# A change to a kernel

A Trainium2 kernel in Tile. Each change is traced through the code before it is run; then its result is given, and at the end why.

## The inputs

From the reference program:

~~~python
D_MODEL = 1024
BATCH = 1
SEQ = 256
DEPTH = 2
DEC_BATCH = 8
DEC_SEQ = 1
PAST_LEN = 2048
PAGE_SIZE = 128
MIX_DIM = D_MODEL
DN_DIM = MIX_DIM // 2
POOL_DIM = MIX_DIM - DN_DIM
DN_HEADS = 4
DN_HEAD_DIM = DN_DIM // DN_HEADS
QKV_DIM = 3 * DN_DIM
CONV_W = 4
CHUNK = 64
POOL_WINDOWS = (2, 4, 8, 16)
POOL_GROUPS = len(POOL_WINDOWS)
POOL_GROUP_DIM = POOL_DIM // POOL_GROUPS
POOL_BUF = max(POOL_WINDOWS) - 1
D_FF = 2816
IN_DIM = QKV_DIM + DN_DIM + 2 * DN_HEADS + POOL_DIM
DN_ALPHA = (2.0 * DEPTH) ** 0.25
DN_BETA = (8.0 * DEPTH) ** -0.25
LN_EPS = 1e-5
RMS_EPS = 1e-6
L2_EPS = 1e-6
kernel_name = "hymba_gdn_pool_macaron_deepnorm_step"
_drawn_inputs = setup_inputs
def setup_inputs(seed: int = 0) -> dict:
    key = jax.random.key(seed)
    ks = iter(jax.random.split(key, 40))
    f32 = jnp.float32
    nrm = lambda shape, scale: jax.random.normal(next(ks), shape, f32) * scale
    inp = {}
    inp['x_prompt'] = nrm((BATCH, SEQ, D_MODEL), 1.0)
    inp['x_sample'] = nrm((DEC_BATCH, DEC_SEQ, D_MODEL), 1.0)
    inp['state_delta'] = nrm((DEPTH, DEC_BATCH, DN_HEADS, DN_HEAD_DIM, DN_HEAD_DIM), 0.05)
    inp['state_conv'] = nrm((DEPTH, DEC_BATCH, CONV_W - 1, QKV_DIM), 1.0)
    inp['state_pool'] = nrm((DEPTH, DEC_BATCH, POOL_BUF, POOL_DIM), 1.0)
    inp['ln1_g'] = 1.0 + nrm((DEPTH, D_MODEL), 0.02)
    inp['ln1_b'] = nrm((DEPTH, D_MODEL), 0.02)
    inp['ffn1_w_gate'] = nrm((DEPTH, D_MODEL, D_FF), D_MODEL ** -0.5)
    inp['ffn1_w_up'] = nrm((DEPTH, D_MODEL, D_FF), D_MODEL ** -0.5)
    inp['ffn1_w_down'] = nrm((DEPTH, D_FF, D_MODEL), DN_BETA * D_FF ** -0.5)
    inp['w_in'] = nrm((DEPTH, D_MODEL, IN_DIM), D_MODEL ** -0.5)
    inp['conv_w'] = nrm((DEPTH, CONV_W, QKV_DIM), CONV_W ** -0.5)
    inp['a_log'] = jnp.log(jax.random.uniform(next(ks), (DEPTH, DN_HEADS), f32, 1.0, 16.0))
    dt = jnp.exp(jax.random.uniform(next(ks), (DEPTH, DN_HEADS), f32, math.log(1e-3), math.log(1e-1)))
    inp['dt_bias'] = dt + jnp.log(-jnp.expm1(-dt))
    inp['onorm_g'] = 1.0 + nrm((DEPTH, DN_HEAD_DIM), 0.02)
    inp['pool_w'] = nrm((DEPTH, POOL_GROUPS, POOL_GROUP_DIM, POOL_GROUP_DIM), POOL_GROUP_DIM ** -0.5)
    inp['pool_scale'] = 1.0 + nrm((DEPTH, POOL_DIM), 0.05)
    inp['w_out'] = nrm((DEPTH, MIX_DIM, D_MODEL), DN_BETA * MIX_DIM ** -0.5)
    inp['ln2_g'] = 1.0 + nrm((DEPTH, D_MODEL), 0.02)
    inp['ln2_b'] = nrm((DEPTH, D_MODEL), 0.02)
    inp['ffn2_w_gate'] = nrm((DEPTH, D_MODEL, D_FF), D_MODEL ** -0.5)
    inp['ffn2_w_up'] = nrm((DEPTH, D_MODEL, D_FF), D_MODEL ** -0.5)
    inp['ffn2_w_down'] = nrm((DEPTH, D_FF, D_MODEL), DN_BETA * D_FF ** -0.5)
    inp['ln3_g'] = 1.0 + nrm((DEPTH, D_MODEL), 0.02)
    inp['ln3_b'] = nrm((DEPTH, D_MODEL), 0.02)
    return inp
def setup_inputs(seed=0):
    import zlib
    import numpy as np
    out = dict(_drawn_inputs(seed))
    spreads = {}
    factors = {'onorm_g': 21.853, 'pool_scale': 3.8}
    for name, (base, spread) in spreads.items():
        noise = np.random.default_rng([zlib.crc32(name.encode()), seed]).standard_normal(out[name].shape)
        drawn = base * np.exp(spread * noise) if base else spread * noise
        out[name] = __import__('jax').numpy.asarray(drawn.astype(out[name].dtype))
    for name, factor in factors.items():
        out[name] = (out[name] * factor).astype(out[name].dtype)
    return out
~~~

## The kernel

This version passes the check below. Parts that the changes do not touch are left out, as marked.

~~~python
from contextlib import ExitStack, nullcontext
import numpy as np
import concourse.bass as bass
import concourse.tile as tile
from concourse import mybir
from concourse._compat import with_exitstack
F32 = mybir.dt.float32
F32R = mybir.dt.float32r
AF = mybir.ActivationFunctionType
ALU = mybir.AluOpType
AX = mybir.AxisListType
PSUM = bass.MemoryType.PSUM
P = 128
D = 1024
KD = D // P
SEQ = 256
NB = 8
T = SEQ + NB
# ... lines 19 to 26 left out
EXT = 15 + SEQ + 16 * NB
NLEV = 7
WB = 3
XB = 3
SB = 3
C_ID = 0
C_M1024 = 128
C_LE = 256
# ... lines 35 to 44 stand in the diff
S_ON = S_PS + 4
S_AL = S_ON + 1
S_DT = S_AL + 4
NSM = S_DT + 4
def constants():
    c = np.zeros((P, NCST), np.float32)
    i = np.arange(P)
    c[:, C_ID:C_ID + P] = np.eye(P)
    c[:, C_M1024:C_M1024 + P] = 1.0 / 1024.0
# ... lines 54 to 60 stand in the diff
            j = j[:, 0].reshape(-1)
            m = (i[:, None] // 2 == j[None, :] // 2) & (i[:, None] % 2 == 1)
        else:
            j = j[:, 1].reshape(-1)
            m = (i[:, None] // (2 * z) == j[None, :] // (2 * z)) & (i[:, None] % (2 * z) < z)
        c[:, C_NEG + lv * 64:C_NEG + (lv + 1) * 64] = -1.0 * m
    for g in range(4):
        w = 2 << g
        c[:, C_INV + 16 * g:C_INV + 16 * g + 16] = 1.0 / np.minimum(w, np.arange(16) + 1)
# ... lines 70 to 75 stand in the diff
    nc = tc.nc
    cpool = ctx.enter_context(tc.tile_pool(name="cpool", bufs=1))
    wpool = ctx.enter_context(tc.tile_pool(name="wpool", bufs=1))
    lpool = ctx.enter_context(tc.tile_pool(name="lpool", bufs=1))
    psm = ctx.enter_context(tc.tile_pool(name="psm", bufs=4, space=PSUM))
    psa = ctx.enter_context(tc.tile_pool(name="psa", bufs=4, space=PSUM))
    ctx.enter_context(tc.manual_schedule(engines={mybir.EngineType.PE}))
    cst = cpool.tile([P, NCST], F32, name="cst")
# ... lines 84 to 87 left out
    RH = cpool.tile([P, KD, T + 2], F32R, name="RH")
    RL = cpool.tile([P, KD, T + 2], F32R, name="RL")
# ... lines 90 to 93 left out
    def ident(n=P):
        return cst[:n, C_ID:C_ID + n]
    def behind(ins):
        return nullcontext() if ins is None else tc.issue_after(ins.ins)
    def tables(name):
        tc.keep_in_program_order(nc.scalar.preload_act_table_set(name))
    def rsqrt(r, v, t):
# ... lines 101 to 103 left out
        nc.vector.scalar_tensor_tensor(t, t, -0.5, r, ALU.mult, ALU.mult)
        nc.vector.scalar_tensor_tensor(r, t, 1.5, r, ALU.add, ALU.mult)
    def split(hi, lo, src):
        ins = nc.scalar.activation(hi, src, AF.Copy)
        nc.vector.tensor_sub(lo, src, hi.bitcast(F32))
        return ins
# ... lines 110 to 116 stand in the diff
                if self.pos == len(self.units):
                    return
                src, extra, pool_lo = self.units[self.pos]
                self.pos += 1
                raw = wpool.tile([P, 2, KD, P], F32, name="wraw", tag="wraw", bufs=3)
# ... lines 122 to 128 left out
                elif self.pos == 2:
# ... lines 130 to 133 left out
                for i in range(2):
                    x = extra + i if extra is not None and extra + i < XB else None
                    if x is not None:
                        hi = self.xp.tile([P, KD, P], F32R, name=f"xhi{x}")
                        lo = self.xp.tile([P, KD, P], F32R, name=f"xlo{x}")
                    else:
                        hi = wpool.tile([P, KD, P], F32R, name="whi", tag="whi", bufs=WB)
                        lo = wpool.tile([P, KD, P], F32R, name="wlo", tag="wlo", bufs=WB)
                    for a0, a1 in cuts:
                        h, r = hi[:, a0:a1], raw[:, i, a0:a1]
                        with behind(self.after_hi):
                            self.last_hi = nc.scalar.activation(h, r, AF.Copy)
                        if i in pool_lo:
                            nc.gpsimd.tensor_sub(lo[:, a0:a1], r, h.bitcast(F32))
                        else:
# ... lines 149 to 155 stand in the diff
                    self.ready.append((hi, lo))
        def flush(self, after):
            for low in self.deferred:
                low(after)
            self.deferred.clear()
# ... lines 161 to 164 left out
        def ahead(self, n):
            while len(self.ready) < n and self.pos < len(self.units):
# ... lines 167 to 177 left out
    W = Weights(units)
    def mm3(ps, w, k, xh, xl, first, last):
        hi, lo = w
        nc.tensor.matmul(ps, hi[:, k, :], xh, start=first, stop=False)
        nc.tensor.matmul(ps, hi[:, k, :], xl, start=False, stop=False)
        nc.tensor.matmul(ps, lo[:, k, :], xh, start=False, stop=last)
# ... lines 184 to 188 left out
    class Norm:
# ... lines 190 to 199 left out
        def columns(self):
            gv, bv = (sm[:, self.l, c:c + 8] for c in (self.c, self.c + 8))
            nc.scalar.activation(RH[:, :, T], gv, AF.Copy, scale=-1.0)
            nc.scalar.activation(RH[:, :, T + 1], bv, AF.Copy)
            nc.vector.scalar_tensor_tensor(RL[:, :, T], gv, -1.0, RH[:, :, T].bitcast(F32), ALU.mult, ALU.subtract)
            nc.vector.tensor_sub(RL[:, :, T + 1], bv, RH[:, :, T + 1].bitcast(F32))
        def shifted(self, m, eng2):
            y = X[:, m, :]
            sq = lpool.tile([P, T], F32, name="sq", tag="sq", bufs=4)
# ... lines 209 to 216 stand in the diff
                nc.gpsimd.tensor_add(self.acc1, X[:, 0, :], y)
                eng2.tensor_add(self.acc2, self.sq0, sq)
            elif m < KD - 1 or self.fold:
                nc.gpsimd.tensor_add(self.acc1, self.acc1, y)
                (eng2 if m < KD - 1 else nc.vector).tensor_add(self.acc2, self.acc2, sq)
            else:
                self.last = sq
        def set_shift(self, p, scale):
            self.shift = lpool.tile([P, T], F32, name="shift", tag="shift")
            nc.scalar.activation(self.shift, p, AF.Copy, scale=scale)
        def add_scaled(self, m, ps, scale):
# ... lines 228 to 232 left out
            nc.vector.scalar_tensor_tensor(y, y, scale, ps, ALU.mult, ALU.add)
# ... lines 234 to 238 left out
        def shift4(self):
            p = psa.tile([P, T], F32, name="pss", tag="ax")
            nc.tensor.matmul(p, cst[:, C_M1024:C_M1024 + P], self.s4, start=True, stop=True)
# ... lines 242 to 247 left out
        def before(self, m, scale):
            if m >= 4:
                nc.vector.scalar_tensor_tensor(X[:, m, :], X[:, m, :], scale, self.shift, ALU.mult, ALU.subtract)
        def centre(self):
            p = psa.tile([P, T], F32, name="psh", tag="ax")
# ... lines 253 to 259 left out
        def add(self, m, ps):
            if m == 0:
                self.columns()
            with tc.high_priority():
                nc.vector.tensor_add(X[:, m, :], ps, X[:, m, :])
                self.shifted(m, nc.vector)
        def stats(self):
            ones = cst[:, C_M1024:C_M1024 + P]
            p1 = psa.tile([P, T], F32, name="ps1", tag="ax")
            p2 = psa.tile([P, T], F32, name="ps2", tag="ax")
            nc.tensor.matmul(p1, ones, self.acc1, start=True, stop=self.fold)
            nc.tensor.matmul(p2, ones, self.acc2, start=True, stop=self.fold)
            if not self.fold:
                nc.tensor.matmul(p1, ones, X[:, KD - 1, :], start=False, stop=True)
                nc.tensor.matmul(p2, ones, self.last, start=False, stop=True)
# ... lines 275 to 277 left out
            nc.scalar.activation(self.dmu, p1, AF.Copy)
            var = lpool.tile([P, T], F32, name="var", tag="shift")
            self.var_op = nc.vector.scalar_tensor_tensor(var, p2, self.eps, m2, ALU.add, ALU.subtract)
            self.rstd = lpool.tile([P, T], F32, name="rstd", tag="rstd")
            with tc.high_priority():
                rsqrt(self.rstd, var, lpool.tile([P, T], F32, name="lnv", tag="s4"))
        def normalise(self):
# ... lines 285 to 287 left out
            for m in range(KD):
                y, h = X[:, m, :], HH[:, m, :]
                nc.vector.scalar_tensor_tensor(y, y, self.g(m), self.rstd, ALU.mult, ALU.mult)
                if m in self.on_pool:
                    nc.scalar.activation(y, y, AF.Identity, bias=self.b(m))
                    nc.scalar.activation(h, y, AF.Copy)
                    nc.gpsimd.tensor_sub(HL[:, m, :], y, h.bitcast(F32))
                else:
                    nc.scalar.activation(h, y, AF.Identity, bias=self.b(m))
                    nc.vector.scalar_tensor_tensor(HL[:, m, :], y, self.b(m), h.bitcast(F32), ALU.add, ALU.subtract)
# ... lines 298 to 301 left out
        def output(self, out):
# ... lines 303 to 306 left out
            for m in (0, 1, 2, 6, 3, 7, 4, 5):
# ... lines 308 to 312 left out
                else:
                    nc.vector.scalar_tensor_tensor(y, y, self.g(m), self.rstd, ALU.mult, ALU.mult)
                    if m > 3:
                        nc.vector.tensor_scalar(y, y, self.b(m), None, ALU.add)
# ... lines 317 to 321 left out
        def raw_product(self, w, nm):
            ps = psm.tile([P, T + 2], F32, name="p" + nm, tag="mm")
            for k in range(KD):
                mm3(ps, w, k, RH[:, k, :], RL[:, k, :], k == 0, k == KD - 1)
            return ps
        def settle(self, ps):
            c = lpool.tile([P, 2], F32, name="fc", tag="fc", bufs=4)
            nc.scalar.activation(c, ps[:, T:T + 2], AF.Copy)
            y = lpool.tile([P, T], F32, name="fa", tag="fa", bufs=2)
            nc.vector.scalar_tensor_tensor(y, self.dmu, c[:, 0:1], ps[:, 0:T], ALU.mult, ALU.add)
            nc.vector.tensor_mul(y, y, self.rstd)
            return y, c[:, 1:2]
    def ffn(src, norm, xnext):
        with tc.tile_pool(name="fp", bufs=1, reuse_waits="tile") as fp:
            gh = [fp.tile([P, T], F32R, name=f"gh{m}") for m in range(KF)]
            gl = [fp.tile([P, T], F32R, name=f"gl{m}") for m in range(KF)]
            def gate(m, y, bias, u, ubias):
# ... lines 339 to 344 left out
                else:
                    nc.scalar.activation(sg, y, AF.Silu, bias=bias)
                    nc.vector.scalar_tensor_tensor(gt, u, ubias, sg, ALU.add, ALU.mult)
                split(gh[m], gl[m], gt)
            first = 0
            if src is not None:
                g0 = src.raw_product(W.get(), "g")
                src.stats()
                W.after, W.after_hi = src.var_op, src.rh_op
# ... lines 354 to 363 left out
            for m in range(first, KF):
                W.ahead(4)
                W.after = W.after_hi = None
# ... lines 367 to 373 left out
            for m in range(KD):
                W.ahead(6 if m > 5 and xnext else 4)
                if m > 4:
                    norm.before(m, 2.0 * ALPHA)
                ps = psm.tile([P, T], F32, name="pd", tag="mm")
                for k in range(KF):
# ... lines 380 to 383 left out
                    if m == 4 and k == 10:
                        norm.shift4()
                        norm.before(m, 2.0 * ALPHA)
                norm.add_scaled(m, ps, 2.0 * ALPHA)
    def mixer(l, src, norm, xstack):
        with tc.tile_pool(name="mp", bufs=1, reuse_waits="tile") as mp:
            cw = lambda j, i: sm[:, l, S_CW + 4 * j + i:S_CW + 4 * j + i + 1]
            sc = lambda name, tag=None: mp.tile([P, 3, H], F32, name=name, tag=tag or name)
            scT = mp.tile([P, 12, 3, NB], F32, name="scT")
# ... lines 393 to 397 left out
            pre = mp.tile([P, 12, NB], F32, name="pre")
            ptmp = mp.tile([P, 12, NB], F32, name="ptmp")
            cwv = sm[:, l, S_CW:S_CW + 48].rearrange("p (j i) -> p j i", i=4)
            tap = lambda i: cwv[:, :, i:i + 1].to_broadcast([P, 12, NB])
# ... lines 402 to 408 left out
            def conv(y, j):
                c = ct[j] = mp.tile([P, T], F32, name=f"c{j}", tag=f"c{j}")[:, 0:SEQ]
                nc.scalar.activation(c, y[:, 0:SEQ], AF.Copy, scale=cw(j, 3))
                nc.scalar.activation(stg[:, j, :], y[:, SEQ - 3:T], AF.Copy)
                for d in (1, 2, 3):
                    nc.vector.scalar_tensor_tensor(c[:, d:SEQ], y[:, 0:SEQ - d], cw(j, 3 - d), c[:, d:SEQ],
                                                   ALU.mult, ALU.add)
# ... lines 416 to 428 left out
            nc.scalar.activation(wb[:, :, 0:8], wba, AF.Copy)
# ... lines 430 to 443 left out
            mp2 = m2stack.enter_context(tc.tile_pool(name="mp2", bufs=1, side="right", reuse_waits="tile"))
# ... lines 445 to 448 left out
            def v_tile(j, after):
                W.defer = j == 3
                W.ahead(2)
                W.defer = False
# ... lines 453 to 456 left out
            mh = [None] * 4 + [RH[:, k, 0:T] for k in range(4)]
            ml = [None] * 4 + [RL[:, k, 0:T] for k in range(4)]
            def p_tile(g):
# ... lines 460 to 464 left out
                nc.scalar.activation(ext[:, 15:15 + SEQ], ps[:, 0:SEQ], AF.Copy)
                smp = ext[:, 15 + SEQ:].rearrange("p (b i) -> p b i", i=16)
                nc.scalar.activation(smp[:, :, 15], ps[:, SEQ:], AF.Copy)
                nc.scalar.dma_start(out=a["o_ptail"][l, g], in_=ext[:, SEQ:])
                cur, lo = ext, 0
                for s in range(g + 1):
                    nx = mp.tile([P, EXT], F32, name="wsum", tag="wsum", bufs=2)
                    d = 1 << s
                    nc.gpsimd.tensor_add(nx[:, lo + d:], cur[:, lo + d:], cur[:, lo:EXT - d])
                    cur, lo = nx, lo + d
                pend[g] = ext, smp, cur
            def p_map(g):
                ext, smp, cur = pend[g]
# ... lines 478 to 484 stand in the diff
                                                   ALU.mult, ALU.subtract)
                    nc.vector.tensor_mul(dm[:, 0:16], cur[:, 15:31], cst[:, C_INV + 16 * g:C_INV + 16 * g + 16])
                    nc.vector.tensor_sub(dm[:, 0:16], dm[:, 0:16], ext[:, 15:31])
                py = psa.tile([P, T], F32, name="py", tag="ax")
                nc.tensor.matmul(py, pw[:, g, :], dm, start=True, stop=True)
                yp = mp.tile([P, T], F32, name="yp", tag="tmp", bufs=4)
                nc.scalar.activation(yp, py, AF.Copy, scale=sm[:, l, S_PS + g:S_PS + g + 1])
                split(mh[4 + g], ml[4 + g], yp)
            q_tile(0)
            pba = psa.tile([P, T], F32, name="pba", tag="ax")
# ... lines 495 to 499 left out
            with tc.high_priority():
                nc.scalar.activation(bar[:, :T], pba[32:40], AF.Copy)
# ... lines 502 to 506 left out
            pbt = psa.tile([P, 3, 8], F32, name="pbt", tag="ax")
            for t in range(3):
                nc.tensor.transpose(pbt[:, t, :], bar[:, t * P:(t + 1) * P], ident(8))
            with tc.high_priority():
# ... lines 511 to 516 left out
                dtb = sm[:, l, S_DT:S_DT + 4].unsqueeze(1).to_broadcast([P, 3, H])
                nc.vector.tensor_add(xa, bat[:, :, 4:8], dtb)
                nc.vector.scalar_tensor_tensor(e_, xa, -1.0, xa, ALU.mult, ALU.max)
# ... lines 520 to 527 left out
                for n in (13, 11, 9, 7, 5, 3):
                    nc.vector.scalar_tensor_tensor(p_, p_, 1.0 / n, y_, ALU.add, ALU.mult)
                nc.vector.scalar_tensor_tensor(p_, p_, 1.0, s_, ALU.add, ALU.mult)
                nc.vector.tensor_scalar_max(xa, xa, 0.0)
                nc.vector.scalar_tensor_tensor(xa, p_, 2.0, xa, ALU.mult, ALU.add)
                gg = sc("gg")
                nc.vector.tensor_mul(gg, xa, nega.unsqueeze(1).to_broadcast([P, 3, H]))
# ... lines 535 to 537 left out
                nc.scalar.activation(gp[:, 0].bitcast(F32R), gg[:, 0:2, :], AF.Copy)
                nc.vector.tensor_sub(gp[:, 1], gg[:, 0:2, :], gp[:, 0])
                ad = mp.tile([NB, 2, H, NB], F32, name="ad")
                as_ = mp.tile([NB, H], F32, name="as_")
                nc.scalar.activation(as_, gg[:NB, 2, :], AF.Exp)
                for i, v in ((0, as_), (1, beta[:NB, 2, :])):
                    nc.vector.tensor_mul(ad[:, i], v.unsqueeze(2).to_broadcast([NB, H, NB]),
                                         ident(NB).unsqueeze(1).to_broadcast([NB, H, NB]))
# ... lines 546 to 554 left out
            lemask = cst[:, C_LE:C_LE + P].unsqueeze(1).to_broadcast([P, H, P])
            with tc.high_priority():
                for t in range(2):
                    for i in range(2):
                        gm = gms[t, i] = mp2.tile([P, H, P], F32R, name="gm", tag=f"{'TU'[t]}{i}")
                        nc.vector.tensor_mul(gm, lemask, gp[:, i, t, :].unsqueeze(2).to_broadcast([P, H, P]))
            for j, (t, msk) in enumerate(((0, gto[:, 1]), (1, gto[:, 0]), (1, gto[:, 1]))):
                pd = psa.tile([P, H, P], F32, name="pdiff", tag="ax")
# ... lines 563 to 568 left out
            nc.gpsimd.tensor_mul(DT[:, :, P:2 * P], DT[:, :, P:2 * P], DT[:, :, P - 1:P].to_broadcast([P, H, P]))
# ... lines 570 to 574 left out
            ssa = mp.tile([P, 2 * H + 2 * H * NB], F32, name="ssa")
# ... lines 576 to 578 left out
            ke = [mp2.tile([P, H, P], F32, name=f"ke{b}") for b in range(2)]
            def sumsq(tiles, dst, keep, t):
                p = psa.tile([P, H, P], F32, name="psq", tag="ax")
                for h in range(H):
                    nc.tensor.transpose(p[:, h, :], tiles[h][:, t * P:(t + 1) * P], ident())
                sq = mp2.tile([P, H, P], F32, name="sq5", tag=f"sq{t}")
                nc.scalar.activation(sq, p, AF.Square)
                if keep is not None:
                    nc.scalar.activation(keep[t], p, AF.Copy)
                nc.vector.tensor_reduce(dst[:, t], sq, AX.X, ALU.add)
# ... lines 589 to 595 left out
            with tc.high_priority():
# ... lines 597 to 599 left out
            norm.centre()
            def scores(dst, rhs, h):
                p1 = psa.tile([P, 3 * P], F32, name="psc", tag="ax")
                nc.tensor.matmul(p1[:, 0:256], ck[h][:, 0:P], rhs, start=True, stop=True)
                nc.tensor.matmul(p1[:, 256:384], ck[h][:, P:2 * P], rhs[:, P:SEQ], start=True, stop=True)
                for i, sl in enumerate((slice(0, 256), slice(256, 384))):
                    nc.vector.scalar_tensor_tensor(dst[:, h, sl], p1[:, sl], wsc[:, i, h:h + 1], DT[:, h, sl],
                                                   ALU.mult, ALU.mult)
            MT = mp.tile([P, H, 3 * P], F32, name="MT")
            for h in range(H):
                with tc.high_priority():
# ... lines 611 to 613 left out
            def run(steps):
                for f in steps:
                    f()
            dec = mp.tile([P, 12, NB], F32, name="dec")
            dsq = mp.tile([P, 12, NB], F32, name="dsq")
# ... lines 619 to 646 left out
            HB = H * NB
            Ss = [None] * H
            dtile = lambda nm, n=HB: mp.tile([P, n], F32, name=nm)
            hb = lambda t: t.rearrange("p (h b) -> p h b", b=NB)
            flat = lambda t: t.rearrange("p h b -> p (h b)")
            dk, dq, dv_ = (flat(dec[:, i:i + 4]) for i in (0, 4, 8))
            ab, qk, us, o8 = dtile("ab", 2 * HB), dtile("qk"), dtile("us"), dtile("o8")
# ... lines 654 to 656 left out
            def s_load(h):
                S = Ss[h] = (mp.tile([P, NB, P], F32, name="S", tag="S", bufs=SB) if h else
                             mp2.tile([P, NB, P], F32, name="S0"))
                nc.sync.dma_start(out=S, in_=a["sdelta"][l, h])
            def decode_sums():
                nc.vector.tensor_copy(kq.rearrange("p (h c) -> p h c", h=H)[:, :, 0:2 * NB]
                                      .rearrange("p h (i b) -> p h i b", i=2),
                                      dec[:, 0:8].rearrange("p (i h) b -> p h i b", i=2))
                pa = psa.tile([P, 2 * HB], F32, name="pa", tag="ax")
                nc.tensor.matmul(pa, cst[:NB, C_ONE:C_ONE + P], ad, start=True, stop=True)
                nc.vector.tensor_copy(ab, pa)
                p = psa.tile([P, 3 * HB], F32, name="pds", tag="ax")
                nc.tensor.matmul(p, cst[:, C_ONE:C_ONE + P], dsq, start=True, stop=True)
# ... lines 670 to 673 left out
            def s_read(x):
                p = psa.tile([2 * HB, 4, P], F32, name="psk", tag="ax")
# ... lines 676 to 679 left out
                def last():
                    reads((2, 3))
                    for b in range(4):
                        own = cst[0:2 * HB, C_DG + 4 * x + b:C_DG + 4 * x + b + 1]
                        if x + b == 0:
                            nc.vector.tensor_scalar(skt, p[:, b, :], own, None, ALU.mult)
                        else:
                            nc.vector.scalar_tensor_tensor(skt, p[:, b, :], own, skt, ALU.mult, ALU.add)
                    for h in range(H):
                        s = Ss[h][:, 4 * x:4 * x + 4, :]
                        nc.gpsimd.tensor_mul(s, s, ab[:, h * NB + 4 * x:h * NB + 4 * x + 4].unsqueeze(2)
                                             .to_broadcast([P, 4, P]))
                return lambda: reads((0, 1)), last
            def s_turn():
                p = psa.tile([P, 2 * HB], F32, name="pskt", tag="ax")
                nc.tensor.transpose(p, skt, ident(2 * HB))
# ... lines 696 to 698 left out
            ust = mp.tile([P, P], F32R, name="ust")
            def stack(i, src_, dst):
                pt = parts[i].rearrange("p (h r b) -> p h r b", h=H, b=NB)
                hi = pt[:, :, 0:2, :] if i == 0 else pt[:, :, 0:3:2, :]
                nc.scalar.activation(hi.bitcast(F32R), hb(src_).unsqueeze(2).to_broadcast([P, H, 2, NB]), AF.Copy)
                nc.gpsimd.tensor_sub(pt[:, :, 2 - i, :], hb(src_), pt[:, :, 0, :])
                p = psa.tile([P, P], F32, name="pst", tag="ax")
                nc.tensor.transpose(p, parts[i], ident())
                nc.scalar.activation(dst, p, AF.Copy)
# ... lines 708 to 712 left out
            def decode_u():
                nc.gpsimd.tensor_mul(us, ab[:, 0:HB], rk8)
                nc.gpsimd.tensor_mul(us, us, sk[:, 0:HB])
                nc.gpsimd.tensor_sub(us, dv_, us)
                nc.gpsimd.tensor_mul(us, us, rk8)
                nc.gpsimd.tensor_mul(us, us, ab[:, HB:])
                nc.gpsimd.tensor_mul(o8, ab[:, 0:HB], sk[:, HB:])
                nc.gpsimd.tensor_mul(qk, qk, us)
                nc.gpsimd.tensor_add(o8, o8, qk)
            vt = [mp2.tile([P, H, P], F32, name=f"vt{b}") for b in range(2)]
            def v_turn(t):
                p = psa.tile([P, H, P], F32, name="pvt", tag="ax")
                for h in range(H):
                    nc.tensor.transpose(p[:, h, :], cv[h][:, t * P:(t + 1) * P], ident())
                nc.vector.tensor_mul(vt[t], p, irk[:, t, :].unsqueeze(2).to_broadcast([P, H, P]))
            def s_prep(h):
                R = (RH, RL)[h % 2]
                nc.gpsimd.tensor_mul(R[:, 4:8, 0:256].rearrange("p a (c n) -> p a c n", c=2),
                                     ust.bitcast(F32).unsqueeze(1).unsqueeze(1).to_broadcast([P, 4, 2, P]),
                                     cst[:, C_ST + h * NB:C_ST + (h + 1) * NB].rearrange("p (a c) -> p a c", c=2)
                                     .unsqueeze(3).to_broadcast([P, 4, 2, P]))
            def s_write(h, xs=(0, 1), after=None):
                S = Ss[h]
                for x in xs:
                    pku = psa.tile([P, 2, 256], F32, name="pku", tag="ax")
                    nc.tensor.matmul(pku, kst, (RH, RL)[h % 2][:, 4 + 2 * x:6 + 2 * x, 0:256],
                                     start=True, stop=True)
                    s4 = S[:, 4 * x:4 * x + 4].rearrange("p b c -> p (b c)")
                    with behind(after):
                        nc.vector.tensor_add(s4, s4, pku.rearrange("p a n -> p (a n)"))
                if xs[-1]:
                    nc.scalar.dma_start(out=a["o_ds"][l, h], in_=S)
            def w_pool(m):
                if m % 2 == 0:
                    W.ahead(2)
                    state["w"] = W.get()
                w = state["w"]
                ps = psm.tile([P, T], F32, name="pop", tag="mm")
                def step(k):
                    mm3(ps, w, 4 * (m % 2) + k, mh[4 + k], ml[4 + k], k == 0, k == 3)
                def add(after=None):
# ... lines 754 to 765 stand in the diff
            def halves(t, z, i):
                return half(t.rearrange("p q c -> p (q c)"), z, i)
            def pairs(t, z):
                return t.rearrange("p q (n z) -> p (q n) z", z=z)
            def masked(lv, dst, src_):
                z = 1 << lv
# ... lines 772 to 778 stand in the diff
                    d, s, m = masked(lv, n[:, 2 * i:2 * i + 2],
                                     MTv[:, 2 * x + i, 0:3:2, :].rearrange("p i (n two z) -> p i n two z", two=2,
                                                                           z=1 << lv)[:, :, :, 1, :])
                    nc.gpsimd.tensor_mul(d, s, m.unsqueeze(1).to_broadcast([P, 2, 64 >> lv, 1 << lv]))
            def level_0(x):
                p = psa.tile([P, 4, P], F32, name="pP", tag="ax")
                for i in range(4):
                    nc.tensor.transpose(p[:, i, :], MTv[:, 2 * x + i // 2, 2 * (i % 2), :], ident())
                d, s, m = masked(0, Q[x], p.rearrange("p i (n two z) -> p i n two z", two=2, z=1)[:, :, :, 0, :])
# ... lines 788 to 821 stand in the diff
            nothing = lambda: None
            for x in range(2):
                pack(1, x)
            for x in range(2):
                level_0(x)
                copy_v(1, x)
            W.flush(state["T"])
            z = z_steps(0)
            run(z[0:5])
            decode_conv()
            for x in range(2):
                pack(2, x)
# ... lines 834 to 840 stand in the diff
                r0, r1 = reads or (nothing, nothing)
# ... lines 842 to 851 stand in the diff
            for lv in range(1, NLEV - 1):
# ... lines 853 to 897 stand in the diff
            with tc.high_priority():
                nc.scalar.activation(ub[1], p, AF.Copy)
            msr, fr = dtile("msr", 2 * H + HB), dtile("fr", 2 * H + HB)
            mst, fst = (t[:, 0:2 * H].rearrange("p (t h) -> p t h", t=2) for t in (msr, fr))
            osd = dtile("osd")
            nc.gpsimd.tensor_mul(osd, o8, o8)
            p = psa.tile([P, HB], F32, name="pod", tag="ax")
            nc.tensor.matmul(p, cst[:, C_ONE:C_ONE + P], osd, start=True, stop=True)
# ... lines 906 to 913 stand in the diff
                for h in range(H):
                    if b == 0:
                        nc.tensor.matmul(po[:, h, :], DT[:, h, 0:128], ub[0][:, h, :], start=True, stop=True)
                    else:
                        nc.tensor.matmul(po[:, h, :], DT[:, h, 128:256], ub[0][:, h, :], start=True, stop=False)
                        nc.tensor.matmul(po[:, h, :], DT[:, h, 256:384], ub[1][:, h, :], start=False, stop=True)
                pos.append(po)
                with tc.high_priority():
                    sq = mp2.tile([P, H, P], F32, name="osq", tag=f"sq{b}")
                    nc.scalar.activation(sq, po, AF.Square)
                    nc.vector.tensor_reduce(mst[:, b, :], sq, AX.X, ALU.add)
            with tc.high_priority():
                nc.vector.scalar_tensor_tensor(mst, mst, 1.0 / P, state["qe"], ALU.mult, ALU.add)
                rsqrt(fr, msr, dtile("ft", 2 * H + HB))
                for h in range(H):
# ... lines 929 to 936 stand in the diff
            uw = mp.tile([P, 2, H, P], F32, name="uw", tag="MT")
            for b in range(2):
                nc.vector.tensor_mul(uw[:, b], ub[b], state["wend"][:, b, :].unsqueeze(2).to_broadcast([P, H, P]))
            p = psa.tile([P, H, P], F32, name="psf", tag="ax")
            for h in range(H):
                for b in range(2):
# ... lines 943 to 950 stand in the diff
                nc.vector.scalar_tensor_tensor(yo[:, :, SEQ:], hb(o8), og, zs[:, :, SEQ:], ALU.mult, ALU.mult)
            lo = []
            for h in range(H):
                mh[h] = mp.tile([P, T], F32R, name=f"mh{h}", tag=f"c{h + 8}")
                ml[h] = mp.tile([P, T], F32R, name=f"ml{h}", tag=f"c{h + 4}")
                po = psa.tile([P, SEQ], F32, name="poT", tag="ax")
                for t in range(2):
                    nc.tensor.transpose(po[:, t * P:(t + 1) * P], on[t][:, h, :], ident())
                with tc.high_priority():
                    with behind(lo[0] if h > 1 else None):
# ... lines 961 to 972 stand in the diff
                if m < 4:
                    W.ahead(6)
                if m % 2 == 0:
                    w = W.get()
# ... lines 977 to 986 stand in the diff
    W.load(1, [lambda: x_in(0), lambda: x_in(2), lambda: [x_in(4), x_in(6)]])
    hi1 = W.last_hi
    W.load(1)
    def constants_in():
        nc.sync.dma_start(out=sm, in_=a["small"])
        nc.sync.dma_start(out=cst, in_=a["cst"])
        nc.scalar.activation(onr, cst[:, C_M1024:C_M1024 + P], AF.Copy)
        nc.scalar.activation(gto, cst[:, C_ONE:C_ONE + 2 * P].rearrange("p (i n) -> p i n", i=2), AF.Copy)
# ... lines 995 to 999 left out
    W.xp = xstack.enter_context(tc.tile_pool(name="xp", bufs=1, side="right", reuse_waits="tile"))
# ... lines 1001 to 1011 left out
_OUTS = [
# ... lines 1013 to 1015 left out
    ("o_cst", (DEPTH, P, 12, 2, NB)),
    ("o_ptail", (DEPTH, 4, P, EXT - SEQ)),
    ("o_ds", (DEPTH, 4, P, NB, P)),
]
def kernel(**inputs):
    import concourse.bacc as bacc
    from concourse.bass_utils import run_bass_kernel_spmd as run
    i = {k: np.asarray(v) for k, v in inputs.items()}
    L = DEPTH
    arr = {}
    arr["xT"] = np.concatenate([i["x_prompt"][0], i["x_sample"][:, 0]], axis=0).T
    for n, s in (("f1", "ffn1"), ("f2", "ffn2")):
        gu = np.stack([i[f"{s}_w_gate"], i[f"{s}_w_up"]], axis=1).reshape(L, 2, KD, P, KF, P)
# ... lines 1029 to 1033 left out
    qp = np.stack([qp[0], qp[1][:, :, ::-1]], axis=3).reshape(L, D, 1024)
    cols = np.concatenate([w[:, :, 512:1024], qp, w[:, :, 1024:1536], w[:, :, 1536:2048]], axis=2)
# ... lines 1036 to 1039 left out
    def kqv(x):
        x = np.concatenate([x[..., 512:1024], x[..., 0:512], x[..., 1024:1536]], axis=-1)
        return x.reshape(x.shape[:-1] + (12, P))
    cw = kqv(i["conv_w"]).transpose(0, 3, 2, 1).reshape(L, P, 48)
    ln = np.stack([i["ln1_g"], i["ln1_b"], i["ln2_g"], i["ln2_b"], i["ln3_g"], i["ln3_b"]], axis=1)
# ... lines 1045 to 1047 left out
    al = np.broadcast_to(i["a_log"][:, None, :], (L, P, 4))
    dt = np.broadcast_to(i["dt_bias"][:, None, :], (L, P, 4))
    arr["small"] = np.concatenate([cw, ln, ps, onrm, al, dt], axis=2).transpose(1, 0, 2)
    arr["cst"] = constants()
    arr["sconv"] = kqv(i["state_conv"]).transpose(0, 4, 3, 2, 1)
    sp = i["state_pool"].reshape(L, NB, 15, 4, P).transpose(0, 3, 4, 1, 2)
    arr["spool"] = np.concatenate([sp, np.zeros(sp.shape[:-1] + (1,), sp.dtype)], axis=-1).reshape(L, 4, P, NB * 16)
# ... lines 1055 to 1058 left out
    for name, x in arr.items():
        x = np.ascontiguousarray(x)
# ... lines 1061 to 1066 left out
    r = run(nc, [arrays], core_ids=[0])
    o = {name: r.results[0]["out_" + name] for name, _ in _OUTS}
    y = o["o_y"].T
    yp = np.ascontiguousarray(y[:SEQ])[None]
    ys = np.ascontiguousarray(y[SEQ:])[:, None]
    dp = np.ascontiguousarray(o["o_dp"].transpose(0, 2, 1, 3))[:, None]
    def chan(x):
        x = np.concatenate([x[..., 4:8, :], x[..., 0:4, :], x[..., 8:12, :]], axis=-2)
        return x.reshape(x.shape[:-2] + (12 * P,))
    ct = chan(o["o_ctail"].transpose(0, 3, 2, 1))
    cst = chan(o["o_cst"].transpose(0, 4, 3, 2, 1))
    cp = np.ascontiguousarray(ct[:, 0:3])[:, None]
    cs = np.ascontiguousarray(np.concatenate([cst, ct[:, 3:][:, :, None]], axis=2))
    pt = o["o_ptail"]
    pp = pt[..., 0:15].transpose(0, 3, 1, 2).reshape(L, 15, 4 * P)
    pp = np.ascontiguousarray(pp)[:, None]
    ps_ = pt[..., 15:].reshape(L, 4, P, NB, 16)[..., 1:].transpose(0, 3, 4, 1, 2)
    ps_ = np.ascontiguousarray(ps_.reshape(L, NB, 15, 4 * P))
    dsm = np.ascontiguousarray(o["o_ds"].transpose(0, 3, 1, 2, 4))
    return yp, ys, dp, cp, pp, dsm, cs, ps_
~~~

## The check

Each version is built for the chip and then run in the instruction-level simulator with its race detector on. The run must end, and the outputs must be finite and agree with the reference within bounds. A version can fail by a data race, a semaphore race, a deadlock, NaN or inf, wrong values, a read of memory that it has not written, or a refusal by the build. The simulator fills memory that was never written with NaN and refuses most reads of bytes that still belong to an earlier tile. Tile gives a tile its slot at its first write; tiles of one tag take their slots in the order in which the code first writes them, while other ready work may be reordered; a deadlock over slots is found when the kernel is built.

## Change 1, to the kernel above

~~~diff
--- before.py
+++ after.py
@@ -35,10 +35,11 @@
 C_ONE = 384
 C_GT = 512
 C_NEG = 640
-C_INV = C_NEG + (NLEV - 1) * 64
+C_INV = C_NEG + NLEV * 64
 C_ST = C_INV + 64
 C_DG = C_ST + H * NB
-NCST = C_DG + NB
+C_HF = C_DG + NB
+NCST = C_HF + 2
 S_CW = 0
 S_LN = 48
 S_PS = S_LN + 48
@@ -54,7 +55,7 @@
     c[:, C_LE:C_LE + P] = i[:, None] <= i[None, :]
     c[:, C_ONE:C_ONE + P] = 1.0
     c[:, C_GT:C_GT + P] = i[:, None] > i[None, :]
-    for lv in range(NLEV - 1):
+    for lv in range(NLEV):
         z = 1 << lv
         j = i.reshape(-1, 2, z)
         if lv == 0:
@@ -70,6 +71,7 @@
     for j in range(H * NB):
         c[32 * (j // NB) + j % NB + NB * np.arange(3), C_ST + j] = 1.0
     c[:, C_DG:C_DG + NB] = i[:, None] % NB == np.arange(NB)[None, :]
+    c[:, C_HF:C_HF + 2] = i[:, None] // 64 == np.arange(2)[None, :]
     return c
 @with_exitstack
 def trunk(ctx: ExitStack, tc: tile.TileContext, a: dict):
@@ -110,7 +112,7 @@
     class Weights:
         def __init__(self, units):
             self.units, self.pos, self.ready, self.xp = units, 0, [], None
-            self.defer, self.deferred = False, []
+            self.defer, self.defer_unit, self.deferred = False, None, []
             self.after = self.after_hi = None
         def load(self, n=1, between=None):
             for _ in range(n):
@@ -149,7 +151,7 @@
                             def low(after, l=lo[:, a0:a1], r=r, h=h):
                                 with behind(after):
                                     nc.vector.tensor_sub(l, r, h.bitcast(F32))
-                            if self.defer and i == 1:
+                            if self.pos == self.defer_unit or self.defer and i == 1:
                                 self.deferred.append(low)
                             else:
                                 low(self.after)
@@ -209,8 +211,8 @@
             nc.scalar.activation(sq, y, AF.Square)
             if self.fold:
                 self.rh_op = nc.scalar.activation(RH[:, m, 0:T], y, AF.Copy, scale=self.g(m))
-                nc.vector.scalar_tensor_tensor(RL[:, m, 0:T], y, self.g(m), RH[:, m, 0:T].bitcast(F32),
-                                               ALU.mult, ALU.subtract)
+                self.rl_op = nc.vector.scalar_tensor_tensor(RL[:, m, 0:T], y, self.g(m), RH[:, m, 0:T].bitcast(F32),
+                                                            ALU.mult, ALU.subtract)
             if m == 0:
                 self.sq0 = sq
             elif m == 1:
@@ -478,7 +480,7 @@
                 wd = 2 << g
                 dm = mp.tile([P, T], F32, name="dm", tag="tmp", bufs=4)
                 csm = cur[:, 15 + SEQ:].rearrange("p (b i) -> p b i", i=16)
-                with tc.high_priority():
+                with tc.high_priority() if g < 3 else nullcontext():
                     nc.vector.scalar_tensor_tensor(dm[:, 16:SEQ], cur[:, 31:15 + SEQ], 1.0 / wd, ext[:, 31:15 + SEQ],
                                                    ALU.mult, ALU.subtract)
                     nc.vector.scalar_tensor_tensor(dm[:, SEQ:], csm[:, :, 15], 1.0 / wd, smp[:, :, 15],
@@ -754,12 +756,14 @@
                     with behind(after):
                         nc.vector.scalar_tensor_tensor(X[:, m, :], X[:, m, :], ALPHA, ps, ALU.mult, ALU.add)
                 steps = [lambda k=k: step(k) for k in range(4)]
-                return steps + [add] if m < 6 else (steps, add)
+                return steps + [add] if m < 5 else (steps, add)
             for h in range(H):
                 s_load(h)
             MTv = MT.rearrange("p h (a c) -> p h a c", a=3)
             quad = lambda nm, n: [mp2.tile([P, 4, n], F32, name=f"{nm}{x}", tag=f"{nm}{x}") for x in (0, 1)]
-            U, Tm, Q, V = quad("U", P), quad("T", P), quad("Q", 64), quad("V", 64)
+            U, Tm, V = quad("U", P), quad("T", P), quad("V", 64)
+            QW = [mp2.tile([P, 2, 4, 64], F32, name=f"QW{x}", tag=f"Q{x}") for x in (0, 1)]
+            Q, W2 = ([t[:, i] for t in QW] for i in (0, 1))
             N = [[None] * NLEV, [None] * NLEV]
             def half(t, z, i):
                 return t.rearrange("p (n two z) -> p n two z", two=2, z=z)[:, :, i, :]
@@ -772,7 +776,7 @@
                 msk = cst[:, C_NEG + 64 * lv:C_NEG + 64 * lv + 64].rearrange("p (n z) -> p n z", z=z)
                 return dst.rearrange("p i (n z) -> p i n z", z=z), src_, msk
             def pack(lv, x):
-                if lv >= NLEV - 1:
+                if lv >= NLEV:
                     return
                 n = N[x][lv] = mp2.tile([P, 4, 64], F32, name="N", tag=f"N{x}", bufs=2)
                 for i in range(2):
@@ -788,34 +792,39 @@
                 with tc.high_priority():
                     nc.vector.tensor_mul(d, s, m.unsqueeze(1).to_broadcast([P, 4, 64, 1]))
                     state["T"] = nc.vector.tensor_add(halves(Tm[x], 1, 0), pairs(Q[x], 1), halves(Tm[x], 1, 0))
+            def two(t, i):
+                return t[:, 2 * i:2 * i + 2, :].rearrange("p q c -> p (q c)")
             def level_p(lv, x):
-                last = lv == NLEV - 1
-                p = psa.tile([P if last else 64, 4, 64], F32, name="pP", tag="ax")
-                for i in range(4):
-                    mt = MTv[:, 2 * x + i // 2, 2 * (i % 2), :] if last else N[x][lv][:, i, :]
-                    nc.tensor.matmul(p[:, i, :], mt, half(Tm[x][:, i, :], 1 << lv, 0), start=True, stop=True)
+                p = psa.tile([P, 4, 64], F32, name="pP", tag="ax")
+                for i in range(2):
+                    nc.tensor.matmul(two(p, i), two(N[x][lv], i), halves(Tm[x][:, 2 * i:2 * i + 2, :], 1 << lv, 0),
+                                     start=True, stop=True)
+                hf = cst[:, C_HF:C_HF + 2].unsqueeze(1).unsqueeze(3).to_broadcast([P, 2, 2, 64])
+                by2 = lambda t: t.rearrange("p (i j) c -> p i j c", j=2)
                 with tc.high_priority():
-                    if last:
-                        nc.vector.tensor_copy(Q[x][64:P], p[64:P])
-                    else:
-                        nc.vector.tensor_copy(Q[x][0:64], p)
+                    nc.vector.tensor_mul(by2(Q[x]), by2(p), hf)
             def level_r(lv, x):
                 p = psa.tile([P, 4, 64], F32, name="pR", tag="ax")
-                for i in range(4):
-                    nc.tensor.matmul(p[:, i, :], U[x][0:64, i, :], Q[x][0:64, i, :], start=True, stop=True)
+                for i in range(2):
+                    nc.tensor.matmul(two(p, i), two(W2[x], i), two(Q[x], i), start=True, stop=True)
                 z = 1 << lv
                 with tc.high_priority():
                     nc.vector.tensor_add(halves(Tm[x], z, 0), pairs(p, z), halves(Tm[x], z, 0))
             def copy_v(lv, x):
                 with tc.high_priority():
                     nc.scalar.activation(pairs(V[x], 1 << lv), halves(Tm[x], 1 << lv, 1), AF.Copy)
-            def turn(lv, x):
-                n = 64 if lv < NLEV - 1 else P
-                p = psa.tile([n, 4, P], F32, name="pUt", tag="ax")
+            def turn(x):
+                p = psa.tile([P, 4, 64], F32, name="pUt", tag="ax")
+                for i in range(2):
+                    nc.tensor.transpose(two(p, i), two(V[x], i), ident())
+                with tc.high_priority():
+                    nc.scalar.activation(W2[x], p, AF.Copy)
+            def turn_all(x):
+                p = psa.tile([P, 4, P], F32, name="pUt", tag="ax")
                 for i in range(4):
-                    nc.tensor.transpose(p[:, i, :], V[x][:, i, :] if n == 64 else Tm[x][:, i, :], ident())
+                    nc.tensor.transpose(p[:, i, :], Tm[x][:, i, :], ident())
                 with tc.high_priority():
-                    nc.scalar.activation(U[x][0:n], p, AF.Copy)
+                    nc.scalar.activation(U[x], p, AF.Copy)
             idb = ident().unsqueeze(1).to_broadcast([P, 4, P])
             for x in range(2):
                 nc.scalar.activation(Tm[x], idb, AF.Copy)
@@ -834,7 +843,7 @@
             norm.less_shift(state["dsq"])
             for x in range(2):
                 level_p(1, x)
-                turn(1, x)
+                turn(x)
                 run(z[5 + 2 * x:7 + 2 * x])
             def z_level(j, first, reads, last):
                 z = z_steps(j)
@@ -842,10 +851,15 @@
                 return [first, *z[0:2]], [*z[2:4], r0, z[4]], [z[5], r1, z[6]], [z[7], last]
             def q_level():
                 q, w, v = q_steps(), w_pool(0), w_pool(1)
-                return [q[0], *w[0:2]], [*w[2:], q[1], q[2]], [q[3], *v[0:2], q[4]], [q[5], *v[2:], q[6], decode_u]
+                return ([q[0], *w[0:2]], [*w[2:], q[1], q[2], decode_u], [q[3], *v[0:2], q[4]],
+                        [q[5], *v[2:], stack_u, q[6]])
+            def stack_u():
+                stack(1, us, ust)
+                s_prep(0)
+                s_prep(1)
             def w_level():
                 w, v = w_pool(2), w_pool(3)
-                return w[0:2], [*w[2:], lambda: stack(1, us, ust)], [*v[0:2], lambda: v_turn(0)], v[2:]
+                return w[0:2], w[2:], [*v[0:2], lambda: v_turn(0)], [lambda: (s_write(0), s_prep(2)), *v[2:]]
             fillers = [lambda: z_level(1, decode_sums, s_read(0), nothing),
                        lambda: z_level(2, lambda: stack(0, dk, kst), s_read(1), nothing),
                        lambda: z_level(3, s_turn, None, norms), q_level, w_level]
@@ -853,45 +867,44 @@
                 steps = fillers[lv - 1]()
                 for x in range(2):
                     level_r(lv, x)
-                    if lv < NLEV - 2:
-                        copy_v(lv + 1, x)
+                    copy_v(lv + 1, x)
                     run(steps[x])
                 for x in range(2):
                     pack(lv + 2, x)
                 for x in range(2):
                     level_p(lv + 1, x)
-                    turn(lv + 1, x)
+                    turn(x)
+                    if lv == NLEV - 2:
+                        turn_all(x)
                     run(steps[2 + x])
             for x in range(2):
                 p = psa.tile([64, 4, 64], F32, name="pU", tag="ax")
                 for i in range(4):
-                    nc.tensor.matmul(p[:, i, :], Q[x][64:P, i, :], U[x][64:P, i, 64:P], start=True, stop=True)
+                    sl = slice(64 * (i % 2), 64 * (i % 2) + 64)
+                    nc.tensor.matmul(p[:, i, :], Q[x][sl, i, :], two(W2[x], i // 2)[sl, 64:P], start=True, stop=True)
                 with tc.high_priority():
-                    nc.vector.tensor_sub(U[x][0:64, :, 64:P], U[x][0:64, :, 64:P], p)
+                    nc.vector.tensor_add(U[x][0:64, :, 64:P], p, U[x][0:64, :, 64:P])
             v_turn(1)
             Ub = lambda h, b: U[h // 2][:, 2 * (h % 2) + b, :]
-            s_prep(0)
-            s_prep(1)
             ub = [mp2.tile([P, H, P], F32, name=f"ub{b}", tag=f"Q{b}") for b in range(2)]
             on = [mp2.tile([P, H, P], F32, name=f"on{b}", tag=f"T{b}") for b in range(2)]
             w4 = w_pool(4)
             run(w4[0:2])
+            s_write(1)
+            s_prep(3)
             p = psa.tile([P, H, P], F32, name="pu1", tag="ax")
             for h in range(H):
                 nc.tensor.matmul(p[:, h, :], Ub(h, 0), vt[0][:, h, :], start=True, stop=True)
             with tc.high_priority():
                 nc.scalar.activation(ub[0], p, AF.Copy)
             run(w4[2:])
-            w5 = w_pool(5)
-            run(w5[0:2])
+            s_write(2)
             p = psa.tile([P, H, P], F32, name="pmu", tag="ax")
             for h in range(H):
                 nc.tensor.matmul(p[:, h, :], MT[:, h, 128:256], ub[0][:, h, :], start=True, stop=True)
             with tc.high_priority():
                 nc.vector.tensor_sub(vt[1], vt[1], p)
-            s_write(0)
-            s_prep(2)
-            run(w5[2:])
+            s_write(3)
             p = psa.tile([P, H, P], F32, name="pu2", tag="ax")
             for h in range(H):
                 nc.tensor.matmul(p[:, h, :], Ub(h, 1), vt[1][:, h, :], start=True, stop=True)
@@ -906,8 +919,6 @@
             md = msr[:, 2 * H:]
             nc.vector.tensor_scalar_mul(md, ssd[:, HB:], RMS_EPS * P)
             nc.vector.scalar_tensor_tensor(md, p, 1.0 / P, md, ALU.mult, ALU.add)
-            s_write(1)
-            s_prep(3)
             pos = []
             for b in range(2):
                 po = psa.tile([P, H, P], F32, name="po", tag="ax")
@@ -929,8 +940,11 @@
                     nc.scalar.activation(on[0][:, h, :], pos[0][:, h, :], AF.Copy, scale=fst[:, 0, h:h + 1])
                 last_on = nc.vector.tensor_mul(on[1], pos[1], fst[:, 1, :].unsqueeze(2).to_broadcast([P, H, P]))
                 nc.vector.tensor_mul(o8, o8, fr[:, 2 * H:])
+            w5, w5_add = w_pool(5)
             w6, w6_add = w_pool(6)
             w7, w7_add = w_pool(7)
+            run(w5)
+            w5_add(last_on)
             run(w6)
             w6_add(last_on)
             sf = mp2.tile([P, H, P], F32, name="sf", tag="vt0")
@@ -943,8 +957,6 @@
                     nc.tensor.matmul(p[:, h, :], ke[b][:, h, :], uw[:, b, h, :], start=b == 0, stop=b == 1)
             nc.scalar.activation(sf, p, AF.Copy)
             nc.scalar.dma_start(out=a["o_dp"][l], in_=sf)
-            s_write(2, (0,), last_on)
-            run(w7)
             yo = mp.tile([P, H, T], F32, name="yo", tag="DT")
             og = sm[:, l, S_ON:S_ON + 1]
             with tc.high_priority():
@@ -961,12 +973,12 @@
                         nc.vector.scalar_tensor_tensor(yo[:, h, :SEQ], po, og, zs[:, h, :SEQ], ALU.mult, ALU.mult)
                     W.after_hi = nc.scalar.activation(mh[h], yo[:, h, :], AF.Copy)
                     lo.append((nc.gpsimd if h == 1 else nc.vector).tensor_sub(ml[h], yo[:, h, :], mh[h].bitcast(F32)))
-            s_write(2, (1,), lo[-1])
-            s_write(3, (0,), lo[-1])
+            run(w7)
             w7_add(lo[-1])
             m2stack.close()
             W.xp = xstack.enter_context(tc.tile_pool(name="xp", bufs=1, side="right", reuse_waits="tile"))
             w = None
+            W.defer_unit = W.pos + 3
             for m in range(KD):
                 with tc.high_priority():
                     W.ahead(4)
@@ -977,10 +989,9 @@
                 ps = psm.tile([P, T], F32, name="pout", tag="mm")
                 for k in range(4):
                     mm3(ps, w, 4 * (m % 2) + k, mh[k], ml[k], k == 0, k == 3)
-                if m == 0:
-                    s_write(3, (1,), lo[-1])
                 norm.add(m, ps)
-            W.after_hi = None
+            W.flush(norm.rl_op)
+            W.defer_unit = W.after_hi = None
     tables("silu_and_others")
     x_in = lambda m: nc.sync.dma_start(out=X[:, m:m + 2, :],
                                        in_=a["xT"][m * P:(m + 2) * P, :].rearrange("(m p) t -> p m t", p=P))
~~~

### Trace

1. Hunks in order.
 - Constants: `C_NEG` has 7 levels instead of 6, and `C_HF` is two columns. `cst` grows by 64 + 2 fp32, or 264 bytes per partition.
 - `Weights`: `defer_unit` and the deferral test.
 - `Norm.shifted`: `rl_op` is kept.
 - `p_map`: priority only for g < 3.
 - `w_pool`: m = 5 now also returns `(steps, add)`.
 - Tiles: `Q` and `W2` become halves of `QW`, tag `Q{x}`.
 - `level_p`, `level_r`, `turn`: two heads-halves per matmul, through tag `ax`; `pack` has a new limit, and `turn_all` is new.
 - Fillers: `decode_u`, `stack_u`, `s_prep` and `s_write` move.
 - Final level: `pU` matmuls read partition slices `sl`.
 - Tail: `s_write`, `w5` and `w7` are reordered, and a flush follows the output loop.

2. Constants at lv = 6: z = 64, `j` becomes shape (1, 2, 64), and `j[:, 1]` is 64..127. The mask `m` is 1 for rows i < 64 in all 64 columns, written as `-1.0 * m` at C_NEG + 384 to C_NEG + 448. `C_INV = C_NEG + NLEV * 64` begins exactly there, so nothing overlaps. `C_HF` is 1 where p // 64 equals the column. Both are written before use.

3. Does `pack(6, x)` index properly? It is reached at lv = 4 through `pack(lv + 2, x)`. `N[x]` has 7 entries, so index 6 exists. The mask has n = 1, z = 64, and the broadcast is [P, 2, 1, 64]. At lv = 5 the call is `pack(7, x)`, which returns. Tag N{x} holds two slots: level 6 takes the slot of level 4, whose last reader, `level_p(4)`, was written at lv = 3. This closes.

4. `level_p`: `two(N, i)` is [128, 128] and the moving operand is 128 columns, so `two(p, i)` receives 128 × 128 fp32. The whole tile is 4·64·4 = 1024 bytes, one bank. Off-diagonal blocks (j of rows ≠ j of columns) are unwanted products; `hf` multiplies them by zero. Rows 64j..64j+63 survive for quad entry 2i + j. `tensor_mul` has one PSUM input and one SBUF constant, which the Trainium skill's PSUM page permits (at most one PSUM tensor input).

5. `turn`: `two(V, i)` is [128, 128], so its transpose has rows (j, c) and columns the original rows. `level_r` sums over 128 partitions of `W2` times the block-diagonal `Q`; cross terms vanish. The result equals V_j·P_j for each entry, added to half 0 of `Tm`. The sign is already in N. Values agree.

6. Is `W2` overwritten too early? `turn` writes it from `V`, which `copy_v(lv + 1, x)` wrote after `level_r(lv, x)` read the old `W2`. For lv = 5, `copy_v(6, x)` now supplies columns 64..127 of `Tm`, and `turn_all` writes all of `U`. All first readers follow writers under these names.

7. The last combination. The lines are `sl = slice(64 * (i % 2), 64 * (i % 2) + 64)` and `nc.tensor.matmul(p[:, i, :], Q[x][sl, i, :], two(W2[x], i // 2)[sl, 64:P], start=True, stop=True)`. By value: `W2[sl, 64:P]` is the transpose of Tm's lower right 64 × 64 block, `Q[sl, i]` is −MTᵀT, and `tensor_add` replaces `tensor_sub`. The arithmetic agrees.

8. Where do these four matmuls run in the array? Each has K = 64 and output partitions 0..63.
 - i = 0: SBUF partitions 0..63, row tile 0, columns 0..63 of `p`.
 - i = 1: SBUF partitions 64..127, row tile 64, columns 64..127.
 - i = 2: row tile 0, columns 128..191.
 - i = 3: row tile 64, columns 192..255.
 All four write the one tile `p`, 1024 bytes per partition, one bank, quadrants 0 and 1. The removed line had `Q[x][64:P, i, :]` for every i, so all writes came from one row tile.

9. Does anything hold i = 1 behind i = 0? The Trainium skill's tensor engine page puts the row tile at the operand's start partition and says matmuls in distinct row groups run concurrently. Its PSUM page says two TensorE writes from different row tiles of one tiling mode into one bank and quadrant raise the collision, at 4 or more fp32 columns per matmul; here there are 64. Within one tile, Tile serialises two different engines on a bank, but two adjacent TensorE instructions get queue order only, and that is not enough across row tiles. Nothing is printed between the four matmuls: no wait, no other bank. The neighbouring `level_p`, `level_r` and `turn` use K = 128, so they do not split by rows. The conflict stands, for x = 0 and x = 1, in each layer.

10. State writes: `s_prep(0)` and `s_prep(1)` follow `stack(1, us, ust)` in `stack_u`; `s_write(0)` in `w_level` comes before `s_prep(2)` refills RH, and `s_write(1)` before `s_prep(3)` refills RL. `w_pool` reads `mh[4..7]`, which are RH chunks 0..3, apart from chunks 4..7. The bodies of `q_steps` and `z_steps` are left out, so whether `decode_u` after `q[2]` has its operands is not decidable here.

11. `w_pool(6)` is now called before `run(w5)`. The weight of m = 5 is a local `w`, so `state["w"]` being replaced is harmless, and its matmuls come first on the PE. The psm tiles are first written in the order w5, w6, w7, within four slots.

12. Deferral: `defer_unit = W.pos + 3` names the third unit loaded from there, at two tiles each. The output loop gets four tiles, all from units before it, and `W.flush(norm.rl_op)` follows the loop. No early read of a deferred low part shows. Whether `fold` holds for this norm is on left-out lines.

13. Weighing: the algebra, the constants, the tags and the moved state writes hold on the printed lines. The alternating row tiles into one bank of `pU` happen on every schedule, since PE order is fixed and the four matmuls are adjacent. The forecast is a PSUM bank conflict between unordered TensorE writes, reported as a race.

Verdict before the run: it fails with a data race (chance of passing: 14 in 100).

### Result

The version failed with a data race.

~~~text
PsumBankConflict: PSUM bank conflict (core 0): PE WRITE(pU_3842) and the earlier PE WRITE(pU_3842) both use PSUM bank 5, partitions 0-31, and nothing orders them: the earlier instruction is PE instruction #2288 and engine PE is only synchronized with PE instructions through #2275. PSUM collision: two Tensor Engine matmuls from different row tiles (stationary operands at SBUF partitions 0 and 64, tiling mode 64x64) write the same PSUM bank quadrant (partitions 0-63 and 0-63) without ordering. The PE array runs different row tiles of one tiling mode concurrently; on trn2 this is NRT error 1004 (PSUM_COLLISION) at 4 or more fp32 columns per matmul and silently wrong sums at 1-2 columns.
Prior Instruction I-3843 :  PE Matmult wait:S[DVE_49]>=355 out=[dt.float32@pU_3842_set:[[256, 64], [1, 64]]] in=[dt.float32@QW0_3301_set+320:[[512, 64], [1, 64]], dt.float32@QW0_3301_set:[[512, 64], [1, 64]]] start_tensor_calc=True stop_tensor_calc=True tile_size=(64, 64) tile_position=(0, 0) 
Current Instruction I-3844 :  PE Matmult out=[dt.float32@pU_3842_set+64:[[256, 64], [1, 64]]] in=[dt.float32@QW0_3301_set+33088:[[512, 64], [1, 64]], dt.float32@QW0_3301_set+32832:[[512, 64], [1, 64]]] start_tensor_calc=True stop_tensor_calc=True tile_size=(64, 64) tile_position=(64, 0) 
~~~

## Trying a fix

Steps 8 and 9 found this. The prior I-3843 is i = 0 (offset 320, tile position (0, 0)); the current I-3844 is i = 1 (offset 33088, tile position (64, 0)), 64 columns further in `pU_3842`. Both use bank 5, instruction #2288 being unordered. Dropping `sl` gives one row tile.

~~~diff
--- before.py
+++ after.py
@@ -881,6 +881,5 @@
                 p = psa.tile([64, 4, 64], F32, name="pU", tag="ax")
                 for i in range(4):
-                    sl = slice(64 * (i % 2), 64 * (i % 2) + 64)
-                    nc.tensor.matmul(p[:, i, :], Q[x][sl, i, :], two(W2[x], i // 2)[sl, 64:P], start=True, stop=True)
+                    nc.tensor.matmul(p[:, i, :], Q[x][:, i, :], two(W2[x], i // 2)[:, 64:P], start=True, stop=True)
                 with tc.high_priority():
                     nc.vector.tensor_add(U[x][0:64, :, 64:P], p, U[x][0:64, :, 64:P])
~~~

Both operands now start at partition 0 and span 128, so all four writes to `pU` share one row tile and queue order suffices. `level_p` wrote every row of `Q`, and `hf` zeroed the half outside each entry, so the sum keeps its value while `W2` is finite. No tile or slot is added. The build already passed, so slots do not deadlock. The remaining risk is a second fault behind this one, in the moved state writes or the deferred flush. Chance of passing: 82 in 100.

The patched version passed the check.

The pass confirms that one row tile for all four `pU` writes ends the conflict and that no second fault stands behind it in the simulator; the patched version was not run on a chip. It cures the fault and adds no wait. It gives up the 64-row slices, and with them any overlap of even and odd entries: half of each K = 128 sum now multiplies zeros, and the result rests on `W2` being finite.

## Why change 1 failed

The rule that decides is on the Trainium skill's PSUM page: matmuls from different row tiles may not write one bank and quadrant at the same time, and software has to order them. Tile adds nothing beyond queue order between two adjacent TensorE writes into one tile, and the message does not count that as ordering here. Before the change, `Q[x][64:P, i, :]` kept every write of the tile in one row tile.

A chip would be expected to raise the collision too: that page measured error 1004 at 4 or more columns, and each matmul here writes 64.

The trace in hindsight. Steps 8 and 9 decided it: they placed the even and odd entries in different row tiles of one bank and found no wait between them. Step 4 gave the ground for the repair: `hf` leaves zeros in the other half of each entry.

Step 10 left `decode_u` after `q[2]` open and step 12 left `fold` open, both on left-out lines. The patched version keeps that order and that flush and passes the check, so neither is a fault there in the simulator.

To carry over. When a change makes the operands' start partition alternate among small matmuls, list the row tile of each write into a PSUM tile: two row tiles of one tiling mode that would write the same quadrant of one bank need different banks, or a wait or an explicit drain, even for disjoint columns. Where one operand is already zero outside its half and the other is finite there, the full partition span keeps them in one row tile.
